# A change to a kernel

A Trainium2 kernel in Tile. Each change is traced through the code before it is run; then its result is given, and at the end why.

## The inputs

From the reference program:

~~~python
D_MODEL = 1024
BATCH = 1
SEQ = 512
DEPTH = 1
HEAD_DIM = 64
SWA_HEADS = 8
SWA_KV_HEADS = 2
SWA_WINDOW = 128
DSA_HEADS = 8
DSA_KV_RANK = 128
IDX_HEADS = 8
IDX_DIM = 64
IDX_TOPK_MAX = 256
DSA_QBLOCK = 128
REL_BUCKETS = 32
REL_MAX_DIST = 128
N_SELF_HEADS = SWA_HEADS + DSA_HEADS
MEM_LEN = 256
MEM_HEADS = 4
MEM_HEAD_DIM = D_MODEL // MEM_HEADS
D_FF = 4 * D_MODEL
DN_ALPHA = (2.0 * DEPTH) ** 0.25
DN_BETA = (8.0 * DEPTH) ** -0.25
LN_EPS = 1e-5
NEG_INF = -1e30
IN_SPLITS = (SWA_HEADS * HEAD_DIM,
             SWA_KV_HEADS * HEAD_DIM,
             SWA_KV_HEADS * HEAD_DIM,
             DSA_HEADS * HEAD_DIM,
             DSA_KV_RANK,
             IDX_HEADS * IDX_DIM,
             IDX_DIM,
             IDX_HEADS)
D_IN = sum(IN_SPLITS)
MIX_WIDTH = (SWA_HEADS + DSA_HEADS) * HEAD_DIM
DEPTH_2 = 2
NUM_MIXERS = 4
RMS_EPS = 1e-6
ROPE_THETA = 500000.0
ATTN_BLOCK = 128
SSM_D_INNER = 2 * D_MODEL
SSM_HEAD_DIM = 64
SSM_D_STATE = 128
SSM_N_GROUPS = 8
def setup_inputs(seed=0):
    out = dict(first_inputs(seed))
    for name, value in second_inputs(seed + 1).items():
        if name != "x":
            out[name + "_2"] = value
    return out
def setup_inputs(seed=0):
    import zlib
    import numpy as np
    out = dict(_drawn_inputs(seed))
    spreads = {}
    factors = {'ln_emb_b': 3.269,
     'b_in': 5.532,
     'swa_sinks': 8.0,
     'dsa_kv_norm_g': 7.299,
     'idx_k_ln_g': 5.038,
     'idx_k_ln_b': 8.0,
     'b_o': 4.535,
     'ln1_b': 3.667,
     'xa_bq': 8.0,
     'xa_bkv': 7.695,
     'xa_bo': 4.431,
     'ln2_b': 3.874,
     'b_up': 7.208,
     'b_down': 5.194,
     'ln3_b': 3.869,
     'final_norm_w_2': 2.852,
     'ssm_conv_b_2': 2.93,
     'ssm_D_2': 6.553,
     'ssm_norm_w_2': 3.889,
     'mla_q_norm_w_2': 8.0,
     'mla_kv_norm_w_2': 8.0}
    for name, (base, spread) in spreads.items():
        noise = np.random.default_rng([zlib.crc32(name.encode()), seed]).standard_normal(out[name].shape)
        drawn = base * np.exp(spread * noise) if base else spread * noise
        out[name] = __import__('jax').numpy.asarray(drawn.astype(out[name].dtype))
    for name, factor in factors.items():
        out[name] = (out[name] * factor).astype(out[name].dtype)
    return out
~~~

## The kernel

This version passes the check below. Parts that the changes do not touch are left out, as marked.

~~~python
import math
from contextlib import ExitStack
import concourse.bass as bass
import concourse.tile as tile
from concourse import mybir
F32 = mybir.dt.float32
F32R = mybir.dt.float32r
AF = mybir.ActivationFunctionType
ALU = mybir.AluOpType
AX = mybir.AxisListType
P = 128
T = 512
D = 1024
NT = T // P
NEG = -1e30
BR = 64
ALPHA = 2.0 ** 0.25
def f32(ap):
    return ap.bitcast(F32)
class Net:
    def __init__(self, ctx, tc, a):
        self.ctx, self.tc, self.nc, self.a = ctx, tc, tc.nc, a
        self.wp = ctx.enter_context(tc.tile_pool(name="wp", bufs=1))
        self.cp = ctx.enter_context(tc.tile_pool(name="cp", bufs=1))
        self.n = 0
        self.sums = {}
        self.late = []
        self.psx = ctx.enter_context(ExitStack())
        self.banks(acc=4, mm=4)
        self.rctx = ExitStack()
        self.consts()
    def nm(self, s):
        self.n += 1
        return f"{s}_{self.n}"
    def defer(self, f):
        self.late.append(f)
    def flush(self, keep=0, n=99):
        while len(self.late) > keep and n > 0:
            self.late.pop(0)()
            n -= 1
    def banks(self, **tags):
        self.psx.close()
        self.ps = self.psx.enter_context(self.tc.tile_pool(name=self.nm("ps"), bufs=1, space=bass.MemoryType.PSUM, reuse_waits="tile"))
        self.tags = tags
    def bank(self, tag):
        return self.ps.tile([P, 512], F32, tag=tag, name=self.nm(tag), bufs=self.tags[tag])
    def acc(self):
        return self.bank("acc")
    def mm(self):
        return self.bank("mm")
    def pool(self, name, side=None):
        return self.tc.tile_pool(name=name, bufs=1, side=side, reuse_waits="tile")
    def load(self, pool, name, shape, key=None, ap=None, bufs=1, tag=None, eng=None):
        t = pool.tile(shape, F32, tag=tag or name, name=self.nm(name), bufs=bufs)
        (eng or self.nc.scalar).dma_start(t, self.a[key or name] if ap is None else ap)
        return t
    def bcast(self, pool, key, n, bufs=1, tag=None, eng=None):
        return self.load(pool, key, [P, n], ap=self.a[key].partition_broadcast(P), bufs=bufs, tag=tag, eng=eng)
    def consts(self):
        nc = self.nc
        self.ident = self.load(self.cp, "ident", [P, P])
        self.identr = self.cp.tile([P, P], F32R, tag="identr", name="identr")
        nc.vector.tensor_copy(self.identr, self.ident)
        self.mhalf = self.cp.tile([P, 16], F32, tag="mhalf", name="mhalf")
        nc.vector.memset(self.mhalf, -0.5)
        self.eps = {}
        for e in (1e-5, 1e-6):
            self.eps[e] = self.cp.tile([P, 1], F32, tag=f"eps{e}", name=self.nm("eps"))
            nc.vector.memset(self.eps[e], 4 * e)
        t = self.cp.tile([P, 1], F32, name="root")
        nc.scalar.activation(t, self.eps[1e-5], AF.Sqrt)
    def rsq(self, v, n):
        self.nc.gpsimd.tensor_tensor(v, v, self.mhalf[:, :n], op=ALU.pow)
    def nrstd(self, pool, v, n, eps):
        nc = self.nc
        y = pool.tile([P, 2], F32, tag="nr", name=self.nm("nr"), bufs=4)
        y0, y1 = y[:, 0:1], y[:, 1:2]
        nc.scalar.activation(y0, v, AF.Sqrt, scale=4.0 / n, bias=self.eps[eps])
        nc.vector.tensor_scalar(v, v, 4.0 / n, 4.0 * eps, op0=ALU.mult, op1=ALU.add)
        nc.vector.reciprocal(y0, y0)
        nc.vector.scalar_tensor_tensor(y1, y0, v, y0, op0=ALU.mult, op1=ALU.mult)
        nc.vector.scalar_tensor_tensor(v, y1, -3.0, y0, op0=ALU.add, op1=ALU.mult)
    def nbcast(self, pool, key, n, eng=None):
        t = self.bcast(pool, key, n, eng=eng)
        self.nc.gpsimd.tensor_scalar(t, t, -1.0, 1.0, op0=ALU.mult, op1=ALU.mult)
        return t
    def wload(self, ap, n=1024, shape=None, leng=None):
        nc = self.nc
        raw = self.wp.tile([P, 1024], F32, tag="wraw", name=self.nm("wraw"), bufs=3)
        h = self.wp.tile([P, 1024], F32R, tag="wh", name=self.nm("wh"), bufs=5)
        l = self.wp.tile([P, 1024], F32R, tag="wl", name=self.nm("wl"), bufs=5)
        nc.sync.dma_start(raw[:, :n], ap)
        nc.scalar.activation(h[:, :n], raw[:, :n], AF.Copy)
        for o in range(0, n, 512):
            e = slice(o, min(n, o + 512))
            (leng or nc.gpsimd).tensor_tensor(l[:, e], raw[:, e], f32(h[:, e]), op=ALU.subtract)
        return h, l
    def mm3(self, out, aH, aL, bH, bL, first, last):
        mm = self.nc.tensor.matmul
        mm(out, aH, bH, start=first, stop=False, skip_group_check=True)
        mm(out, aH, bL, start=False, stop=False, skip_group_check=True)
        mm(out, aL, bH, start=False, stop=last, skip_group_check=True)
    def split(self, H, L, src, scale=None, bias=None, leng=None):
        nc = self.nc
        if bias is not None and scale is not None:
            raise ValueError
        if bias is not None:
            nc.scalar.activation(H, src, AF.Identity, bias=bias)
            nc.vector.scalar_tensor_tensor(L, src, bias, f32(H), op0=ALU.add, op1=ALU.subtract)
        elif scale is not None:
            nc.scalar.activation(H, src, AF.Copy, scale=scale)
            nc.vector.scalar_tensor_tensor(L, src, scale, f32(H), op0=ALU.mult, op1=ALU.subtract)
        else:
            nc.scalar.activation(H, src, AF.Copy)
            (leng or nc.vector).tensor_tensor(L, src, f32(H), op=ALU.subtract)
    def split_g(self, H, L, src, F, bias):
        nc = self.nc
        nc.scalar.activation(H, src, AF.Identity, bias=bias)
        nc.scalar.activation(F, src, AF.Identity, bias=bias)
        nc.gpsimd.tensor_tensor(L, F, f32(H), op=ALU.subtract)
    def gemm_s(self, aps, X, evac, ntok=T, pre=(), tags=("mm",), load=None):
        XH, XL = X
        for i, ps in enumerate(pre):
            evac(i, ps[:, :ntok])
        for i in range(len(pre), len(aps)):
            wh, wl = (load or self.wload)(aps[i])
            ps = self.bank(tags[i % len(tags)])
            for k in range(8):
                c = slice(k * P, (k + 1) * P)
                self.mm3(ps[:, :ntok], wh[:, c], wl[:, c], XH[:, k, :ntok], XL[:, k, :ntok], k == 0, k == 7)
            evac(i, ps[:, :ntok])
            self.flush(n=1)
    def gemm_lead(self, aps, X, tags):
        XH, XL = X
        W = [self.wload(ap) for ap in aps]
# ... lines 136 to 145 left out
    def gemm_m(self, aps, nk, X, evac, nhs=2, nt=NT, tail=4, leng=None):
        XH, XL = X
        nc2 = nk // 2
        for nh in range(nhs):
# ... lines 150 to 162 left out
            if tl:
                W = [self.wload(aps[nh * nc2 + c], leng=leng) for c in range(nc2 - tl, nc2)]
# ... lines 165 to 173 left out
    def gemm_q(self, aps, nk, X, evac, tag="mm", tags=()):
        XH, XL = X
# ... lines 176 to 179 left out
        def part(ps, qs, ts, W):
            first = True
            for y, qn in enumerate(qs):
                for k in range(nk):
                    wh, wl = W[y * n4 + k // 4]
                    n = slice((k % 4) * 256, (k % 4) * 256 + 256)
                    for i, t in enumerate(ts):
                        q = slice(t * P, (t + 1) * P)
                        o = (y + i) * 256
                        self.mm3(ps[:, o:o + 256], XH[:, k, q], XL[:, k, q], wh[:, n], wl[:, n], first, k == nk - 1)
                        first = False
        for qn in range(4 - tq):
            W = [self.wload(aps[qn * n4 + c]) for c in range(n4)]
# ... lines 193 to 197 left out
        W = [self.wload(aps[(4 - tq) * n4 + c]) for c in range(tq * n4)]
# ... lines 199 to 203 left out
    def ln_part(self, pool, t, r, ps, cs):
        if cs.start == 0:
            self.sums[t] = (pool.tile([P, 4], F32, tag="lnsum", name=self.nm("lnsum"), bufs=4), [])
        sm, parts = self.sums[t]
        i = len(parts)
        parts.append(cs)
        self.nc.vector.tensor_tensor_reduce(out=r[:, cs], in0=ps, in1=r[:, cs], scale=1.0, scalar=0.0, op0=ALU.add, op1=ALU.add, accum_out=sm[:, i:i + 1])
    def ln_finish(self, pool, t, r, g, b, eps=1e-5):
        nc = self.nc
        sm, parts = self.sums.pop(t)
        nm = pool.tile([P, 1], F32, tag="lnmu", name=self.nm("lnmu"), bufs=4)
        va = pool.tile([P, 1], F32, tag="lnvar", name=self.nm("lnvar"), bufs=4)
        jk = pool.tile([P, D], F32, tag="jk", name=self.nm("jk"), bufs=1)
        nc.vector.tensor_reduce(out=nm, in_=sm[:, :len(parts)], axis=AX.X, op=ALU.add)
        nc.vector.tensor_scalar_mul(nm, nm, -1.0 / D)
        nc.scalar.activation(jk, r, AF.Square, bias=nm, accum_out=va)
        self.nrstd(pool, va, D, eps)
        nc.vector.scalar_tensor_tensor(r, r, nm, g, op0=ALU.add, op1=ALU.mult)
        nc.vector.scalar_tensor_tensor(r, r, va, b, op0=ALU.mult, op1=ALU.add)
    def xpose(self, y, XT, t, nk=8, k0=0, tag="mm"):
        nc = self.nc
        q = slice(t * P, (t + 1) * P)
        for kb in range(0, nk, 4):
            m = min(4, nk - kb)
            ps = self.bank(tag)
            for k in range(m):
                nc.tensor.transpose(ps[:, k * P:(k + 1) * P], y[:, (kb + k) * P:(kb + k + 1) * P], self.ident)
            s = ps[:, :m * P].rearrange("p (k c) -> p k c", c=P)
            ks = slice(k0 + kb, k0 + kb + m)
            self.split(XT[0][:, ks, q], XT[1][:, ks, q], s)
    def pair(self, pool, shape, name, bufs=1, tag=None):
        tag = tag or name
        return (pool.tile(shape, F32R, tag=tag + "H", name=self.nm(name + "H"), bufs=bufs),
                pool.tile(shape, F32R, tag=tag + "L", name=self.nm(name + "L"), bufs=bufs))
    def block1(self, dbg):
        nc, a = self.nc, self.a
        ctx = self.sub = ExitStack()
        R = self.R = self.ctx.enter_context(self.pool("R"))
        self.dram = self.ctx.enter_context(self.tc.tile_pool(name="dram", bufs=1, space=bass.MemoryType.DRAM))
        self.hd = [self.dram.tile([P, D], F32, name=f"hd{t}") for t in range(NT)]
# ... lines 244 to 252 left out
        W = [wk(0)]
# ... lines 254 to 265 left out
        for t in range(NT):
            r = res[t]
            st = lnp.tile([P, 2, 6], F32, tag="st", name=self.nm("st"), bufs=2)
            mv = lnp.tile([P, 2], F32, tag="mv", name=self.nm("mv"), bufs=2)
# ... lines 270 to 281 left out
        dp = ctx.enter_context(self.tc.tile_pool(name="dp", bufs=1, space=bass.MemoryType.DRAM))
        usd = dp.tile([8, BR, 384], F32, name="usd")
        udd = dp.tile([8, BR, 640], F32, name="udd")
# ... lines 285 to 291 left out
        masks = {n: ap.tile([P, (n + 1) * P], F32R, name=f"mk{n}") for n in range(1, NT)}
        snk = self.bcast(ap, "swa_sinks", 8)
        iw = ap.tile([P, NT, 8], F32, name="iw")
# ... lines 295 to 307 left out
        ms = [ap.tile([P, 328], F32, tag="ms", name=self.nm("ms"), bufs=4) for _ in range(NT)]
# ... lines 309 to 318 left out
        cf = ap.tile([P, NT, P], F32, name="cf")
        ikf = ap.tile([P, NT, P], F32, name="ikf")
        ssq = ap.tile([P, NT], F32, name="ssq")
        junk = ap.tile([P, P], F32, name="junk")
        for v in vp:
            nc.gpsimd.memset(f32(v), 0.0)
        st = ap.tile([P, NT, 6], F32, name="ikst")
        mv = ap.tile([P, NT, 2], F32, name="ikmv")
# ... lines 327 to 339 left out
        ikr = ap.tile([P, NT], F32, name="ikr")
# ... lines 341 to 348 left out
        def ev_iq(i, ps):
            L = self.mp.tile([P, T], F32R, tag="vo", name=self.nm("ql"), bufs=2)
            for x, lo in zip(iq, (0, 64)):
                b = slice(lo, lo + 64)
                nc.scalar.activation(x[b, i, :], ps[b], AF.Identity, bias=bs[b, i:i + 1])
                nc.vector.scalar_tensor_tensor(L[b], ps[b], bs[b, i:i + 1], f32(x[b, i, :]), op0=ALU.add, op1=ALU.subtract)
            for x, lo in zip(iq, (0, 64)):
                nc.sync.dma_start(f32(x[64 - lo:128 - lo, i, :]), f32(L[lo:lo + 64]))
        def ev(i, ps):
            if i < 4:
                return ev_iq(i, ps)
            H, L = [None, ka, (x[:, i - 5, :] for x in qa), (x[:, i - 9, :] for x in qb)][0 if i < 4 else 1 if i < 5 else 2 if i < 9 else 3]
            if 4 <= i < 9:
                F = self.mp.tile([P, T], F32, tag="vo", name=self.nm("qf"), bufs=2)
                self.split_g(H, L, ps, F, bs[:, i:i + 1])
            else:
                self.split(H, L, ps, bias=bs[:, i:i + 1])
# ... lines 366 to 377 left out
        for n in range(1, NT):
            w = (n + 1) * P
            q = slice(n * P, (n + 1) * P)
            sc = scs[n] = tk.tile([P, w], F32, name=f"sc{n}")
            for h in range(8):
# ... lines 383 to 387 left out
                rl = self.mp.tile([P, 512], F32, tag="vo", name=self.nm("rl"), bufs=2)
# ... lines 389 to 394 left out
        def rnd():
            for n in range(1, NT):
                m8 = tk.tile([P, 8], F32, tag="m8", name=self.nm("m8"), bufs=4)
                nc.vector.max(out=m8, in_=scs[n])
                nc.vector.match_replace(out=scs[n], in_to_replace=m8, in_values=scs[n], imm_value=-3e38)
        for i in range(16):
            rnd() if i < 3 else self.defer(rnd)
        def mask():
            for n in range(1, NT):
                nc.vector.tensor_scalar(masks[n], scs[n], -2e38, NEG, op0=ALU.is_gt, op1=ALU.mult)
# ... lines 405 to 423 left out
        def proj(h):
            half = slice((h % 2) * 64, (h % 2) * 64 + 64)
            uc = slice((h // 2) * P, (h // 2 + 1) * P)
            bt = dq.tile([P, 512], F32, tag="bB", name=self.nm("bB"), bufs=1)
            self.bias_tile(bt, udd, h, 640, 512)
            ps = self.mm()
            self.mm3(ps, ukH[half, uc], ukL[half, uc], qb[0][half, h // 2, :], qb[1][half, h // 2, :], True, True)
            ql = self.pair(dq, [P, T], "ql", bufs=2)
            self.split(ql[0], ql[1], ps, scale=0.125)
            st[h] = (bt, ql)
        def scores(h, n):
            bt, ql = st[h]
            w = (n + 1) * P
            return self.probs(dq, lambda ps: self.dsa_scores(ql, cT, masks, n, ps, w), w, bt[:, 512 - w:], 1.0, bufs=4)
        def out(h, PT):
            po = self.bank("pv")
            self.attn_pv(po, cM, PT, slice(0, P))
            ol = self.pair(sp, [P, T], "ol", bufs=2)
            self.split(ol[0], ol[1], po)
            if h % 2 == 0:
                st["o"] = self.bank("uv")
            uv = slice(h * P, (h + 1) * P)
            self.mm3(st["o"], uvH[:, uv], uvL[:, uv], ol[0], ol[1], h % 2 == 0, h % 2 == 1)
            if h % 2 == 1:
                self.split(mix[0][:, 4 + h // 2, :], mix[1][:, 4 + h // 2, :], st["o"])
# ... lines 449 to 462 left out
    def res_tiles(self, ctx, load=False):
        pool = ctx.enter_context(self.pool(self.nm("res")))
        res = [pool.tile([P, D], F32, name=self.nm("res")) for _ in range(NT)]
        if load:
            for t in range(NT):
                self.nc.scalar.dma_start(res[t], self.hd[t])
        return res
# ... lines 470 to 475 left out
            def ev(t, cs, ps, last):
                r = self.res[t]
                self.ln_part(lnp, t, r, ps, cs)
                if last:
                    self.ln_finish(lnp, t, r, g, b)
                    self.defer(lambda: self.xpose(r, xt, t, tag="tr"))
# ... lines 482 to 487 left out
    def mem_load(self, ctx, rp):
        nc, a = self.nc, self.a
        mp = self.mp = ctx.enter_context(self.pool("mem", "right"))
        self.kd = self.dram.tile([P, 2048], F32, name="kd")
        self.vd = self.dram.tile([P, 2048], F32, name="vd")
        mt = self.mt = self.pair(mp, [P, 8, 256], "mt")
        def memT(i):
            raw = rp.tile([P, 1024], F32, tag="mraw", name=self.nm("mraw"), bufs=2)
            nc.sync.dma_start(raw, a["memT"][:, i * 1024:(i + 1) * 1024])
            d = [x[:, i * 4:(i + 1) * 4, :].rearrange("p k t -> p (k t)") for x in mt]
            self.split(d[0], d[1], raw, leng=nc.gpsimd if i else None)
        return memT
    def mem_k(self, W, wk):
        nc, a, mp = self.nc, self.a, self.mp
        def evk(i, ps):
            o = mp.tile([P, 256], F32, tag="ko", name=self.nm("ko"), bufs=3)
            nc.scalar.activation(o, ps, AF.Identity, bias=self.kb[:, i:i + 1])
            nc.sync.dma_start(self.kd[:, i * 256:(i + 1) * 256], o)
        self.gemm_s(range(8), self.mt, evk, ntok=256, tags=("acc",), load=lambda i: W[i] if i < len(W) else wk(i))
    def mem_v(self):
        nc, a, mp = self.nc, self.a, self.mp
        def evv(t, nh, ps):
            o = mp.tile([P, 512], F32, tag="vo", name=self.nm("vo"), bufs=2)
            nc.vector.tensor_tensor(o, ps, self.vb[:, nh * 512:nh * 512 + 512], op=ALU.add)
            nc.sync.dma_start(self.vd[:, t * 1024 + nh * 512:t * 1024 + nh * 512 + 512], o)
        self.gemm_m([a["xa_wv"][i] for i in range(8)], 8, self.mt, evv, nt=2, tail=0)
    def block1b(self, dbg):
# ... lines 515 to 518 left out
        for i, src in enumerate((self.kd, self.vd)):
            for j in range(2):
                raw = xp.tile([P, 1024], F32, tag="kvraw", name=self.nm("kvraw"), bufs=2)
# ... lines 522 to 528 left out
        def evq(i, ps):
            self.split(qT[0][:, i, :], qT[1][:, i, :], ps, bias=bq[:, i:i + 1])
# ... lines 531 to 534 left out
        def scores(h):
            S = xp.tile([P, 4, 256], F32, tag="S", name=self.nm("S"), bufs=2)
            mx = xp.tile([P, 4], F32, tag="mx", name=self.nm("mx"), bufs=3)
            den = xp.tile([P, 4], F32, tag="den", name=self.nm("den"), bufs=3)
            for n0 in (0, 2):
# ... lines 540 to 547 left out
                for n in (n0, n0 + 1):
                    nc.scalar.activation(S[:, n, :], ps[:, (n - n0) * 256:(n - n0) * 256 + 256], AF.Exp, bias=mx[:, n:n + 1], scale=1.0 / 16, accum_out=den[:, n:n + 1])
                nc.vector.reciprocal(den[:, n0:n0 + 2], den[:, n0:n0 + 2])
                for n in (n0, n0 + 1):
                    nc.gpsimd.tensor_scalar(S[:, n, :], S[:, n, :], den[:, n:n + 1], 1.0, op0=ALU.mult, op1=ALU.mult)
            return S
        S = scores(0)
        self.gemm_s([a["xa_wq"][i] for i in range(6, 8)], self.xt, lambda i, ps: evq(i + 6, ps))
        ao = self.pair(self.Rb, [P, 8, T], "xb")
        for h in range(4):
            nS = scores(h + 1) if h < 3 else None
            PT = []
# ... lines 560 to 572 left out
            S = nS
# ... lines 574 to 586 left out
        for hf in range(2):
            fT = [self.pair(self.Rb, [P, 8, T], "xb"), self.pair(self.Rc, [P, 4096], "xc")]
            fT[1] = [x.rearrange("p (k t) -> p k t", t=T) for x in fT[1]]
            def evu(i, ps):
                r = fp.tile([P, T], F32, tag="rl", name=self.nm("rl"), bufs=2)
                m = hf * 16 + i
                nc.scalar.activation(r, ps, AF.Relu, bias=bu[:, m:m + 1])
                nc.vector.tensor_tensor(r, r, r, op=ALU.mult)
                f = fT[i // 8]
                self.split(f[0][:, i % 8, :], f[1][:, i % 8, :], r)
# ... lines 597 to 603 left out
            def evd(t, nh, ps):
                r = self.res[t]
                hs = slice(nh * 512, nh * 512 + 512)
                if hf == 0:
                    nc.vector.tensor_tensor(r[:, hs], ps, r[:, hs], op=ALU.add)
                else:
                    self.ln_part(fp, t, r, ps, hs)
                if hf == 1 and nh == 1:
                    self.ln_finish(fp, t, r, g, b)
                    nc.sync.dma_start(self.hd[t], r)
                    un = self.rms(fp, r, nw)
                    self.defer(lambda: self.xpose(un, u, t))
            F = [_Cat([f[x][:, k, :] for f in fT for k in range(8)]) for x in range(2)]
            self.gemm_m([a["w_down"][hf * 16 + i] for i in range(16)], 16, F, evd, tail=4 if hf else 0)
        self.u = u
        W = self.gate0_w()
# ... lines 620 to 626 left out
    def rms(self, pool, r, w, ss=None, out=None):
        nc = self.nc
        un = pool.tile([P, D], F32, tag="un", name=self.nm("un"), bufs=2)
        if ss is None:
            ss = pool.tile([P, 1], F32, tag="ss", name=self.nm("ss"), bufs=4)
            nc.scalar.activation(un, r, AF.Square, accum_out=ss)
        self.nrstd(pool, ss, D, 1e-6)
        for i, h in enumerate((slice(0, D),) if out is None else (slice(0, 512), slice(512, D))):
            nc.vector.scalar_tensor_tensor(un[:, h], r[:, h], ss, w[:, h], op0=ALU.mult, op1=ALU.mult)
            if out is not None:
                (nc.sync, nc.scalar)[i].dma_start(out[:, h], un[:, h])
        return un
    def rms_part(self, pool, t, r, ps, cs, last):
        nc = self.nc
        if cs.start == 0:
            self.sums[t] = (pool.tile([P, 4], F32, tag="sq", name=self.nm("sq"), bufs=4), [])
# ... lines 643 to 646 left out
        jk = pool.tile([P, 256], F32, tag="jk", name=self.nm("jk"), bufs=1)
        nc.scalar.activation(jk, r[:, cs], AF.Square, accum_out=sm[:, i:i + 1])
        if last:
            ss = pool.tile([P, 1], F32, tag="ss", name=self.nm("ss"), bufs=4)
            nc.vector.tensor_reduce(out=ss, in_=sm, axis=AX.X, op=ALU.add)
            return ss
    def swa(self, c2, mix, qa, ka, vp, snk, usd, fill):
        nc = self.nc
        sp = c2.enter_context(self.pool("swa"))
        nsnk = sp.tile([P, 8], F32, name="nsnk")
        nc.vector.tensor_scalar_mul(nsnk, snk, -1.0)
        heads = [(pr, kv) for pr in range(4) for kv in range(2)]
        def scores(pr, kv):
            h = pr + 4 * kv
            half = slice(kv * 64, kv * 64 + 64)
            bt = sp.tile([P, 256], F32, tag="bA", name=self.nm("bA"), bufs=2)
            self.bias_tile(bt, usd, h, 384, 256)
            Ss = []
            for n0 in (0, 2):
                ps = self.bank("sc")
                S = sp.tile([P, 2, 256], F32, tag="S", name=self.nm("S"), bufs=4)
                mx = sp.tile([P, 2], F32, tag="mx", name=self.nm("mx"), bufs=4)
                den = sp.tile([P, 2], F32, tag="den", name=self.nm("den"), bufs=4)
                es = sp.tile([P, 2], F32, tag="es", name=self.nm("es"), bufs=4)
# ... lines 671 to 677 left out
                for i in range(2):
                    lo = 0 if n0 + i else P
                    nc.vector.tensor_tensor_reduce(out=S[:, i, lo:], in0=ps[:, i * 256 + lo:i * 256 + 256], in1=bt[:, lo:], scale=-0.125, scalar=nsnk[:, h:h + 1], op0=ALU.add, op1=ALU.min, accum_out=mx[:, i:i + 1])
                    nc.scalar.activation(S[:, i, lo:], S[:, i, lo:], AF.Exp, bias=mx[:, i:i + 1], scale=-1.0, accum_out=den[:, i:i + 1])
                nc.scalar.activation(es, mx, AF.Exp, bias=snk[:, h:h + 1])
                nc.vector.tensor_tensor(den, den, es, op=ALU.add)
                nc.vector.reciprocal(den, den)
# ... lines 685 to 689 left out
        S = scores(*heads[0])
        for x, (pr, kv) in enumerate(heads):
# ... lines 692 to 694 left out
            PT = self.pair(sp, [P, 896], "PTA", bufs=2)
# ... lines 696 to 712 left out
            S = nS
    def rows_load(self, ap):
        return (self.load(ap, "bk_swa", [32, 384]), self.load(ap, "bk_dsa", [32, 640]), self.load(ap, "ng_swa", [8, 384]),
                self.load(ap, "ng_dsa", [8, 640]), self.load(ap, "rel_bias", [32, 16]))
    def bias_tile(self, bt, ud, h, n, w):
        for lo in range(0, P, BR):
            self.nc.scalar.dma_start(bt[lo:lo + BR], bass.AP(ud.tensor, ud.offset + h * BR * n + 127 - lo, [[n - 1, BR], [1, w]]))
    def bias_rows(self, ap, rows, usd, udd):
# ... lines 721 to 726 left out
        for lo, hi in ((0, 512), (512, 640)):
            ps = self.mm()
            nc.tensor.matmul(ps[0:8, 0:hi - lo], rb[:, 8:16], bkd[:, lo:hi], start=True, stop=True)
            nc.vector.tensor_tensor(ud[:, lo:hi], ps[0:8, 0:hi - lo], ngd[:, lo:hi], op=ALU.add)
        nc.scalar.dma_start(usd, us.unsqueeze(1).to_broadcast([8, BR, 384]))
        nc.scalar.dma_start(udd, ud.unsqueeze(1).to_broadcast([8, BR, 640]))
    def dsa_scores(self, ql, cT, masks, n, ps, w):
        q = slice(n * P, (n + 1) * P)
        if n:
            self.nc.tensor.matmul(ps[:, :w], self.identr, masks[n][:, :w], start=True, stop=False, skip_group_check=True)
        self.mm3(ps[:, :w], ql[0][:, q], ql[1][:, q], cT[0][:, :w], cT[1][:, :w], n == 0, True)
    def probs(self, sp, scores, w, bias, scale, bufs=6):
# ... lines 739 to 741 left out
        S = sp.tile([P, 512], F32, tag="S", name=self.nm("S"), bufs=bufs)
        mx = sp.tile([P, 1], F32, tag="mx", name=self.nm("mx"), bufs=8)
        den = sp.tile([P, 1], F32, tag="den", name=self.nm("den"), bufs=8)
        s = S[:, :w]
        nc.vector.tensor_tensor_reduce(out=s, in0=ps[:, :w], in1=bias, scale=-scale, scalar=3e38, op0=ALU.add, op1=ALU.min, accum_out=mx)
        nc.scalar.activation(s, s, AF.Exp, bias=mx, scale=-1.0, accum_out=den)
        nc.vector.reciprocal(den, den)
        nc.gpsimd.tensor_scalar(s, s, den, 1.0, op0=ALU.mult, op1=ALU.mult)
        return S
    def probs_t(self, S, n, PT):
        w = (n + 1) * P
        pt = self.bank("tr")
        for j in range(n + 1):
            c = slice(j * P, (j + 1) * P)
            self.nc.tensor.transpose(pt[:, c], S[:, c], self.ident)
        d = []
        for x in PT:
            b = x[:, n * P:(n + 1) * P]
            d.append(b if n == 0 else bass.AP(b.tensor, b.offset, [b.ap[0], [384, n + 1], [1, P]]))
        self.split(d[0], d[1], pt[:, :w] if n == 0 else pt[:, :w].rearrange("p (j c) -> p j c", c=P))
    def attn_pipeline(self, sp, nh, proj, scores, out):
        proj(0)
        S = [scores(0, n) for n in range(NT)]
        for h in range(nh):
            PT = self.pair(sp, [P, 1664], "PT", bufs=2)
# ... lines 767 to 774 left out
            S = nS
    def attn_pv(self, po, V, PT, vs):
        for j in range(NT):
            o = slice(j * 512, j * 384 + 512)
            self.mm3(po[:, j * P:], V[0][:, j, vs], V[1][:, j, vs], PT[0][:, o], PT[1][:, o], j == 0, j == 3)
    def block2a(self, dbg):
        nc, a, u = self.nc, self.a, self.u
        self.rcc.close()
        ctx = self.sub = ExitStack()
        hp = ctx.enter_context(self.pool("ssmc"))
        tri = self.load(hp, "tri", [P, P])
        dt = hp.tile([P, NT, 32], F32, name="dt")
        acum = hp.tile([P, NT, 32], F32, name="acum")
        ea = hp.tile([P, NT, 32], F32, name="ea")
        wde = hp.tile([P, NT, 32], F32, name="wde")
        dec = hp.tile([P, NT, 32], F32, name="dec")
        acd = self.dram.tile([P, P], F32, name="acd")
        cw = self.load(hp, "conv_w", [P, 32, 4])
        cb = self.load(hp, "conv_b", [P, 32])
        nwg = self.load(hp, "ssm_norm_w", [P, 16])
        nc.gpsimd.tensor_scalar(cw, cw, 0.5, 1.0, op0=ALU.mult, op1=ALU.mult)
        nc.gpsimd.tensor_scalar(cb, cb, 0.5, 1.0, op0=ALU.mult, op1=ALU.mult)
        yp = self.pair(self.Rb, [P, 8, T], "xb")
        yT = [f32(x) for x in yp]
        Y = []
# ... lines 800 to 802 left out
        G = [{"xbc": [], "zs": []} for _ in range(9)]
        def conv(g, i, ps):
            m = 4 * g + i
            o = gp.tile([P, T], F32, tag="xbc", name=self.nm("xbc"), bufs=5)
            nc.scalar.activation(o, ps, AF.Identity, bias=cb[:, m:m + 1], scale=cw[:, m, 3:4])
            for j in range(1, 4):
                nc.vector.scalar_tensor_tensor(o[:, j:], ps[:, :T - j], cw[:, m, 3 - j:4 - j], o[:, j:], op0=ALU.mult, op1=ALU.add)
            th = gp.tile([P, T], F32, tag="th", name=self.nm("th"), bufs=1)
            nc.scalar.activation(th, o, AF.Tanh)
            nc.vector.scalar_tensor_tensor(o, th, 1.0, o, op0=ALU.add, op1=ALU.mult)
            G[g]["xbc"].append(o)
        def proj(g, i):
            if g < 8:
                self.gemm_s([a["ssm_xbc"][4 * g + i]], u, lambda _, ps: conv(g, i, ps))
        def gate(g, tp):
# ... lines 818 to 828 left out
            z = gp.tile([P, 2, 256], F32, tag="zs", name=self.nm("zs"), bufs=4)
            pz = pz.rearrange("p (t c) -> p t c", c=256)
            nc.scalar.activation(z, pz, AF.Tanh, scale=0.5)
            nc.vector.scalar_tensor_tensor(z, z, 1.0, pz, op0=ALU.add, op1=ALU.mult)
            G[g]["zs"].append(z)
        def prep(g):
# ... lines 835 to 840 left out
            BT = self.pair(gp, [P, T], "BT", bufs=1)
            CT = d["CT"] = self.pair(gp, [P, T], "CT", bufs=2)
# ... lines 843 to 848 left out
            cbm = d["cbm"] = gp.tile([P, NT, P], F32, tag="cbm", name=self.nm("cbm"), bufs=2)
            nc.vector.tensor_tensor(cbm, ps.rearrange("p (c t) -> p c t", t=P), tri.unsqueeze(1).to_broadcast([P, NT, P]), op=ALU.mult)
            ps = self.bank("px")
            for c in range(3):
# ... lines 853 to 855 left out
            xk = gp.tile([P, NT, 256], F32, tag="xk", name=self.nm("xk"), bufs=1)
            for tp in range(2):
                px = self.bank("px")
                for m in range(4):
                    nc.tensor.transpose(px[:, m * P:(m + 1) * P], xbc[2 + m % 2][:, (2 * tp + m // 2) * P:(2 * tp + m // 2 + 1) * P], self.ident)
                nc.scalar.activation(xk[:, 2 * tp:2 * tp + 2, :], px.rearrange("p (t c) -> p t c", c=256), AF.Copy)
            bc = lambda v, n: v[:, :n, hs].unsqueeze(3).to_broadcast([P, n, 4, 64])
            xd = gp.tile([P, NT, 256], F32, tag="xd", name=self.nm("xd"), bufs=1)
            XX = d["X"] = gp.tile([P, NT, 2, 256], F32R, tag="X", name=self.nm("X"), bufs=1)
            for tp in range(2):
                t2 = slice(2 * tp, 2 * tp + 2)
                nc.vector.tensor_tensor(v4(xd[:, t2, :]), v4(xk[:, t2, :]), dt[:, t2, hs].unsqueeze(3).to_broadcast([P, 2, 4, 64]), op=ALU.mult)
                self.split(XX[:, t2, 0, :], XX[:, t2, 1, :], xd[:, t2, :])
            xw = gp.tile([P, NT, 256], F32, tag="xd", name=self.nm("xw"), bufs=1)
            W = d["W"] = self.pair(gp, [P, 3, 256], "W", bufs=1)
            nc.gpsimd.tensor_tensor(v4(xw[:, 0:3, :]), v4(xk[:, 0:3, :]), bc(wde, 3), op=ALU.mult)
            self.split(W[0], W[1], xw[:, 0:3, :])
            y0 = d["y0"] = gp.tile([P, NT, 256], F32, tag="y0", name=self.nm("y0"), bufs=1)
            nc.gpsimd.tensor_tensor(v4(y0), v4(xk), dsk.unsqueeze(1).unsqueeze(3).to_broadcast([P, NT, 4, 64]), op=ALU.mult)
        def core(g, c):
            d = G[g]
            XX, W, CT, Bt = d["X"], d["W"], d["CT"], d["Bt"]
            hs = slice(4 * g, 4 * g + 4)
            q = slice(c * P, (c + 1) * P)
            ch = lambda v: v[:, c, hs].unsqueeze(2).to_broadcast([P, 4, 64])
            Dm = gp.tile([P, 4, P], F32, tag="Dm", name=self.nm("Dm"), bufs=3)
            nc.scalar.dma_start(Dm, acd[c * 32 + 4 * g:c * 32 + 4 * g + 4, :].partition_broadcast(P))
            for h in range(4):
                nc.vector.tensor_scalar(Dm[:, h, :], Dm[:, h, :], acum[:, c, 4 * g + h:4 * g + h + 1], 0.0, op0=ALU.subtract, op1=ALU.min)
            nc.scalar.activation(Dm, Dm, AF.Exp)
            nc.vector.tensor_tensor(Dm, Dm, d["cbm"][:, c, :].unsqueeze(1).to_broadcast([P, 4, P]), op=ALU.mult)
            M = self.pair(gp, [P, 4, P], "M", bufs=2)
            self.split(M[0], M[1], Dm)
            py = self.bank("py")
            if c:
                E = self.pair(gp, [P, 256], "E", bufs=2)
# ... lines 892 to 899 left out
            if c < NT - 1:
                pst = self.bank("px")
                self.mm3(pst[:, :256], Bt[0][:, q], Bt[1][:, q], W[0][:, c, :], W[1][:, c, :], True, True)
                sn = gp.tile([P, 256], F32, tag="st", name=self.nm("st"), bufs=2)
# ... lines 904 to 913 left out
            if c:
                yo = gp.tile([P, 256], F32, tag="yo", name=self.nm("yo"), bufs=1)
# ... lines 916 to 918 left out
            ss = gp.tile([P, 1], F32, tag="gss", name=self.nm("gss"), bufs=4)
            sqj = gp.tile([P, 256], F32, tag="yo", name=self.nm("sqj"), bufs=1)
            nc.scalar.activation(sqj, y, AF.Square, accum_out=ss)
            nc.vector.tensor_scalar(ss, ss, 1.0 / 256, 4e-6, op0=ALU.mult, op1=ALU.add)
            self.rsq(ss, 1)
            nc.vector.tensor_scalar_mul(y, y, ss)
            def tr():
                pt = self.bank("px")
                for i in range(2):
                    nc.tensor.transpose(pt[:, i * P:(i + 1) * P], y[:, i * P:(i + 1) * P], self.ident)
                k = (2 * g) % 8
                src = pt[:, :256].rearrange("p (k c) -> p k c", c=P)
                if g == 7:
                    for i in range(2):
                        self.split(*[x[:, q] for x in Y[k + 8 + i]], src[:, i, :], scale=nwg[:, k + 8 + i:k + 9 + i])
                    return
                dst = yT[g // 4][:, k:k + 2, q]
                if g < 4:
                    nc.scalar.activation(dst, src, AF.Copy)
                else:
                    ys = y.rearrange("p (k c) -> p k c", c=P)
                    nc.scalar.activation(ys, src, AF.Copy)
                    nc.sync.dma_start(dst, ys)
            d[f"tr{c}"] = tr
        self.banks(mm=3, px=3, py=1, po=1)
        self.ssm_dt(gp, G[0]["zs"], dt, acum, ea, wde, dec, tri, acd)
        for i, ps in enumerate(self.pre):
            conv(0, i, ps)
# ... lines 947 to 949 left out
        def split_first():
            yd = self.pair(self.R, [P, 8, T], "xa")
            for k in range(8):
                Y.append([x[:, k, :] for x in yd])
                self.split(*Y[k], yT[0][:, k, :], scale=nwg[:, k:k + 1])
            H1 = self.Rb.tile([P, 8, T], F32R, tag="xbH", name=self.nm("xbH"), bufs=1)
            for k in range(8):
                Y.append([H1[:, k, :], yp[1][:, k, :]])
        def split_second():
            for k in range(8, 14):
                self.split(*Y[k], yT[1][:, k - 8, :], scale=nwg[:, k:k + 1])
        for g in range(8):
            if g == 7:
# ... lines 963 to 985 left out
        Y = [_Cat([y[x] for y in Y]) for x in range(2)]
# ... lines 987 to 989 left out
        def evo(t, cs, ps, last):
            ss = self.rms_part(jp, t, res[t], ps, cs, last)
            if last:
                nc.sync.dma_start(self.hd[t], res[t])
                un = self.rms(jp, res[t], nw, ss)
                self.defer(lambda: self.xpose(un, xt, t, tag="px"))
        self.gemm_q([a["ssm_out"][i] for i in range(16)], 16, Y, evo, tags=('mm', 'mm', 'py'))
# ... lines 997 to 1001 left out
    def gate0_w(self):
        return [self.wload(self.a["ssm_z0"][:, c * 864:c * 864 + nk * 288], n=nk * 288) for c, nk in enumerate((3, 3, 2))]
    def gate0(self, ps, W, t):
        u = self.u
        q = slice(t * P, (t + 1) * P)
        for k in range(8):
            wh, wl = W[k // 3]
            n = slice((k % 3) * 288, (k % 3) * 288 + 288)
            self.mm3(ps[:, :288], u[0][:, k, q], u[1][:, k, q], wh[:, n], wl[:, n], k == 0, k == 7)
        return ps
    def ssm_gate0(self, gp, v, db, zs):
        nc = self.nc
        W = self.gate0_w()
        for t in range(NT):
            ps = self.zpre[t] if t < len(self.zpre) else self.gate0(self.bank("px"), W, t)
            if t % 2 == 0:
                zs.append(gp.tile([P, 2, 256], F32, tag="zs", name=self.nm("zs"), bufs=4))
            z = zs[-1][:, t % 2, :]
            nc.vector.tensor_tensor(v[:, t, :], ps[:, 256:288], db, op=ALU.add)
            nc.scalar.activation(z, ps[:, :256], AF.Tanh, scale=0.5)
            nc.vector.scalar_tensor_tensor(z, z, 1.0, ps[:, :256], op0=ALU.add, op1=ALU.mult)
    def ssm_dt(self, gp, zs, dt, acum, ea, wde, dec, tri, acd):
        nc, a, u = self.nc, self.a, self.u
        scr = gp.tile([P, NT, 256], F32, tag="y0", name=self.nm("dts"), bufs=1).rearrange("p t c -> p (t c)")
# ... lines 1026 to 1029 left out
        nc.scalar.dma_start(na, a["ssm_A_log"].partition_broadcast(P))
        bc = lambda v: v.unsqueeze(1).to_broadcast([P, NT, 32])
        nc.scalar.activation(na, na, AF.Exp)
        nc.vector.tensor_scalar_mul(na, na, -1.0)
        v, e, z, z2, q = [t3(x) for x in sl[:5]]
        self.ssm_gate0(gp, v, db, zs)
        nc.vector.scalar_tensor_tensor(e, v, -1.0, v, op0=ALU.mult, op1=ALU.min)
        nc.scalar.activation(e, e, AF.Exp)
        nc.vector.tensor_scalar_add(z, e, 2.0)
        nc.vector.reciprocal(z, z)
# ... lines 1040 to 1047 left out
        nc.vector.tensor_tensor(v, dt, bc(na), op=ALU.mult)
        self.defer(lambda: self.ssm_cum(sl, v, dt, acum, ea, wde, dec, tri, acd))
    def ssm_cum(self, sl, v, dt, acum, ea, wde, dec, tri, acd):
        nc, a = self.nc, self.a
        ps = self.bank("py")
        nc.tensor.matmul(ps[:, :P], tri, v.rearrange("p t h -> p (t h)"), start=True, stop=True)
        acf = acum.rearrange("p t h -> p (t h)")
        nc.scalar.activation(acf, ps[:, :P], AF.Copy)
        nc.scalar.activation(ea, acum, AF.Exp)
        sel = sl[6]
        nc.scalar.dma_start(sel, a["lastrow"])
        def rest():
            pt = self.bank("py")
            nc.tensor.transpose(pt[:, :P], acf, self.ident)
            at = sl[5]
            nc.vector.tensor_copy(at, pt[:, :P])
            nc.sync.dma_start(acd, at)
            ps = self.bank("po")
            nc.tensor.matmul(ps[:, :P], sel, acf, start=True, stop=True)
            pe = ps[:, :P].rearrange("p (t h) -> p t h", h=32)
            nc.scalar.activation(dec, pe, AF.Exp)
            nc.vector.tensor_tensor(wde, pe, acum, op=ALU.subtract)
            nc.scalar.activation(wde, wde, AF.Exp)
            nc.vector.tensor_tensor(wde, wde, dt, op=ALU.mult)
        self.defer(rest)
    def block2b(self, dbg):
# ... lines 1074 to 1082 left out
        zd = self.dram.tile([P, 16, T], F32, name="zd")
        with self.pool("mlain") as ip, self.pool("mlaz", "right") as zp:
            def evz(i, ps):
                z = zp.tile([P, T], F32, tag="z", name=self.nm("z"), bufs=3)
                nc.scalar.activation(z, ps, AF.Silu)
                nc.sync.dma_start(zd[:, i, :], z)
# ... lines 1089 to 1100 left out
            krf = ip.tile([P, NT, P], F32, name="krf")
            for t in range(NT):
                p1, p2 = accs[t], acc2[t // 2][:, (t % 2) * 256:(t % 2) * 256 + 256]
                cn = ip.tile([P, 640], F32, tag="cn", name=self.nm("cn"), bufs=4)
                ss = ip.tile([P, 2], F32, tag="css", name=self.nm("css"), bufs=4)
                nc.scalar.activation(cn[:, :384], p1[:, :384], AF.Square, accum_out=ss[:, 0:1])
                nc.scalar.activation(cn[:, 384:], p2, AF.Square, accum_out=ss[:, 1:2])
                nc.vector.tensor_scalar(ss[:, 0:1], ss[:, 0:1], 1.0 / 384, 1e-6, op0=ALU.mult, op1=ALU.add)
                nc.vector.tensor_scalar(ss[:, 1:2], ss[:, 1:2], 1.0 / 256, 1e-6, op0=ALU.mult, op1=ALU.add)
                self.rsq(ss, 2)
                nc.vector.scalar_tensor_tensor(cn[:, :384], p1[:, :384], ss[:, 0:1], qw, op0=ALU.mult, op1=ALU.mult)
                nc.vector.scalar_tensor_tensor(cn[:, 384:], p2, ss[:, 1:2], kw, op0=ALU.mult, op1=ALU.mult)
                kx = ip.tile([P, 64], F32, tag="kx", name=self.nm("kx"), bufs=2)
                nc.scalar.activation(kx, p1[:, 384:448], AF.Copy)
                self.rope(ip, krf[:, t, 0:64].unsqueeze(1), kx.unsqueeze(1), cs[:, t:t + 1, :], sn[:, t:t + 1, :], 1)
                nc.vector.tensor_copy(krf[:, t, 64:128], krf[:, t, 0:64])
                def tr(cn=cn, t=t):
                    self.xpose(cn[:, :384], cq, t, nk=3, tag="acc")
                    self.xpose(cn[:, 384:], ckv, t, nk=2, tag="acc")
                self.defer(tr)
            def trk():
                ps = self.acc()
                for t in range(NT):
                    nc.tensor.transpose(ps[:, t * P:(t + 1) * P], krf[:, t, :], self.ident)
                for x in kr:
                    nc.scalar.activation(x, ps, AF.Copy)
                nc.vector.tensor_tensor(kr[1][64:, :], ps[64:], f32(kr[1][64:, :]), op=ALU.subtract)
            self.defer(trk)
            self.gemm_s([a["mla_z"][i] for i in range(4, 16)], u, lambda i, ps: evz(i + 4, ps))
# ... lines 1130 to 1133 left out
        VV = self.pair(self.Rb, [P, 8, T], "xb")
        self.banks(sc=2, tr=2, pv=2, mm=2)
        sc = 192.0 ** -0.5
        hp = ctx.enter_context(self.pool("mlah"))
        st = {}
        def rotq(b):
            wh, wl = self.wload(a["mla_qr"][b], n=768)
            st["qr", b] = [VV[hh // 2][:, 4 + 2 * (b % 2) + hh % 2, :] for hh in range(4)]
            def stack(ro, t):
                q = slice(t * P, (t + 1) * P)
                ps = self.bank("tr")
                for hh in range(4):
                    nc.tensor.transpose(ps[:, hh * P:(hh + 1) * P], ro[:, hh, :, :], self.ident)
                for i, x in enumerate(VV):
                    sl = slice(4 + 2 * (b % 2), 6 + 2 * (b % 2))
                    s2 = ps[:, i * 256:i * 256 + 256].rearrange("p (h t) -> p h t", t=P)
                    nc.scalar.activation(x[:, sl, q], s2, AF.Copy)
                    nc.vector.tensor_tensor(x[0:64, sl, q], s2[0:64], f32(x[0:64, sl, q]), op=ALU.subtract)
            for tp in range(2):
                pq = self.bank("mm" if b else "pv")
# ... lines 1154 to 1159 left out
                for i in range(2):
                    t = 2 * tp + i
                    src = pq[:, i * 256:i * 256 + 256].rearrange("p (h d) -> p h d", d=64)
                    ro = hp.tile([P, 4, 2, 64], F32, tag="ro", name=self.nm("ro"), bufs=2)
                    self.rope(hp, ro[:, :, 0, :], src, cs[:, t:t + 1, :].to_broadcast([P, 4, 32]), sn[:, t:t + 1, :].to_broadcast([P, 4, 32]), 4)
                    nc.gpsimd.tensor_copy(ro[:, :, 1, :], ro[:, :, 0, :])
                    self.defer(lambda ro=ro, t=t: stack(ro, t))
        def proj(h):
# ... lines 1168 to 1172 left out
            if hh % 2 == 0:
# ... lines 1174 to 1177 left out
                V = [x[:, 2 * vb:2 * vb + 2, :].rearrange("p a (b c) -> p (a b) c", c=256) for x in VV]
# ... lines 1179 to 1189 left out
            zt = hp.tile([P, T], F32, tag="zt", name=self.nm("zt"), bufs=2)
            nc.scalar.dma_start(zt, zd[:, h, :])
            ps = self.mm()
            for k in range(3):
                c = slice((hh % 2) * 384 + k * P, (hh % 2) * 384 + (k + 1) * P)
                self.mm3(ps, qh[:, c], ql[:, c], cq[0][:, k, :], cq[1][:, k, :], k == 0, k == 2)
            qn = self.pair(hp, [P, T], "qn", bufs=2)
            self.split(qn[0], qn[1], ps)
            ps = self.mm()
            for k in range(2):
                c = slice((hh % 2) * 256 + k * P, (hh % 2) * 256 + (k + 1) * P)
                self.mm3(ps, kh[:, c], kl[:, c], ckv[0][:, k, :], ckv[1][:, k, :], k == 0, k == 1)
            kn = self.pair(hp, [P, T], "kn", bufs=2)
            self.split(kn[0], kn[1], ps)
            self.flush()
# ... lines 1205 to 1207 left out
        def scores(h, n):
            qn, kn, _, _, qr = st[h]
            w = (n + 1) * P
            q = slice(n * P, (n + 1) * P)
            def mms(ps):
                self.mm3(ps[:, :w], qn[0][:, q], qn[1][:, q], kn[0][:, :w], kn[1][:, :w], True, False)
                nc.tensor.matmul(ps[:, :w], qr[:, q], kr[1][:, :w], start=False, stop=False, skip_group_check=True)
                nc.tensor.matmul(ps[:, :w], qr[64:, q], kr[0][64:, :w], start=False, stop=True, skip_group_check=True)
            return self.probs(hp, mms, w, dmask[:, 512 - w:], sc)
        def out(h, PT):
            _, _, zt, V, _ = st[h]
            po = self.bank("pv")
            self.attn_pv(po, V, PT, slice((h % 2) * P, (h % 2 + 1) * P))
            if h < 8:
                nc.vector.tensor_tensor(oT[0][:, h, :], po, zt, op=ALU.mult)
            else:
                nc.vector.tensor_tensor(zt, po, zt, op=ALU.mult)
                nc.sync.dma_start(oT[1][:, h - 8, :], zt)
        self.attn_pipeline(hp, 16, proj, scores, out)
        ctx.close()
        free = (0, 1, 4, 5, 2, 3, 6, 7)
        O = self.split_out(op, lambda k: [x[:, free[k], :] for x in VV], self.R, "xaH")
# ... lines 1230 to 1232 left out
        def evo(t, cs, ps, last):
            ss = self.rms_part(jp, t, res[t], ps, cs, last)
            if last:
                self.rms(jp, res[t], nw, ss, out=self.out[t * P:(t + 1) * P, :])
        self.gemm_q([a["mla_out"][i] for i in range(16)], 16, O, evo, tags=('mm', 'mm', 'sc', 'sc'))
    def split_out(self, src, dst, pool, tag, scale=None):
        S = [f32(x) for x in src]
        H1 = None
        H, L = [], []
        for k in range(16):
            if k < 8:
                h, l = dst(k)
            else:
                if H1 is None:
                    H1 = pool.tile([P, 8, T], F32R, tag=tag, name=self.nm(tag), bufs=1)
                h, l = H1[:, k - 8, :], src[1][:, k - 8, :]
            self.split(h, l, S[k // 8][:, k % 8, :], scale=None if scale is None else scale[:, k:k + 1])
            H.append(h)
            L.append(l)
        return _Cat(H), _Cat(L)
    def rope(self, pool, out, x, cs, sn, nh):
        nc = self.nc
        t = pool.tile([P, nh, 32], F32, tag=f"rt{nh}", name=self.nm("rt"), bufs=2)
        t2 = pool.tile([P, nh, 32], F32, tag=f"rt{nh}", name=self.nm("rt"), bufs=2)
        x1, x2 = x[:, :, 0:32], x[:, :, 32:64]
        nc.vector.tensor_tensor(t, x2, sn, op=ALU.mult)
        nc.vector.tensor_tensor(out[:, :, 0:32], x1, cs, op=ALU.mult)
        nc.vector.tensor_tensor(out[:, :, 0:32], out[:, :, 0:32], t, op=ALU.subtract)
        nc.vector.tensor_tensor(t2, x1, sn, op=ALU.mult)
        nc.vector.tensor_tensor(out[:, :, 32:64], x2, cs, op=ALU.mult)
        nc.vector.tensor_tensor(out[:, :, 32:64], out[:, :, 32:64], t2, op=ALU.add)
class _Cat:
    def __init__(self, parts):
        self.parts = parts
    def __getitem__(self, i):
        p, k, q = i
        return self.parts[k][p, q]
# ... lines 1270 to 1291 left out
    def bucket(n):
        n = np.maximum(n, 0)
        nf = np.maximum(n, 1).astype(np.float32)
        large = 16 + (np.log(nf / np.float32(16)) / np.float32(math.log(8.0)) * np.float32(16)).astype(np.int32)
        return np.where(n < 16, n, np.minimum(large, 31))
# ... lines 1297 to 1368 left out
def s_tiles(w):
    import numpy as np
    K, M = w.shape
    return np.ascontiguousarray(w.reshape(K // P, P, M // P, P).transpose(2, 1, 0, 3).reshape(M // P, P, K))
def m_tiles(w):
    import numpy as np
    K, N = w.shape
    return np.ascontiguousarray(w.reshape(K // 256, 2, P, N // 512, 512).transpose(3, 0, 2, 1, 4).reshape(N // 512 * (K // 256), P, 1024))
STOPS = {"block1": ("win", "swa", "dsa", "ln1"), "block1b": ("ln2", "ffn"), "block2a": ("ssm",)}
def q_tiles(w):
    import numpy as np
    K, N = w.shape
    return np.ascontiguousarray(w.reshape(K // 512, 4, P, N // 256, 256).transpose(3, 0, 2, 1, 4).reshape(N // 256 * (K // 512), P, 1024))
def build(tc, a, out, dbg=None, stop=None):
    with ExitStack() as ctx:
        n = Net(ctx, tc, a)
        n.stop = stop
        dbg = {} if dbg is None else dbg
        n.out = out
        for f in (n.block1, n.block1b, n.block2a, n.block2b):
            f(dbg)
            n.sub.close()
            if stop in STOPS.get(f.__name__, ()):
                n.rctx.close()
                return
def kernel(**inputs):
    import concourse.bacc as _bacc
    import concourse.tile as _tile
    from concourse.bass_utils import run_bass_kernel_spmd as _run
    arrays = {"in_" + k: v for k, v in host(inputs).items()}
    nc = _bacc.Bacc("TRN2", target_bir_lowering=False, num_devices=1)
    aps = {k[3:]: nc.dram_tensor(k, v.shape, F32, kind="ExternalInput").ap() for k, v in arrays.items()}
    out = nc.dram_tensor("out_0_dram", [T, D], F32, kind="ExternalOutput").ap()
    with _tile.TileContext(nc, schedule_with_timeline_sim=True) as tc:
        build(tc, aps, out)
    r = _run(nc, [arrays], core_ids=[0])
    return r.results[0]["out_0_dram"].reshape(1, T, D)
~~~

## The check

Each version is built for the chip and then run in the instruction-level simulator with its race detector on. The run must end, and the outputs must be finite and agree with the reference within bounds. A version can fail by a data race, a semaphore race, a deadlock, NaN or inf, wrong values, a read of memory that it has not written, or a refusal by the build. The simulator fills memory that was never written with NaN and refuses most reads of bytes that still belong to an earlier tile. Tile gives a tile its slot at its first write; tiles of one tag take their slots in the order in which the code first writes them, while other ready work may be reordered; a deadlock over slots is found when the kernel is built.

## Change 1, to the kernel above

~~~diff
--- before.py
+++ after.py
@@ -785,6 +785,7 @@
         tri = self.load(hp, "tri", [P, P])
         dt = hp.tile([P, NT, 32], F32, name="dt")
         acum = hp.tile([P, NT, 32], F32, name="acum")
+        nacum = self.nacum = hp.tile([P, NT, 32], F32, name="nacum")
         ea = hp.tile([P, NT, 32], F32, name="ea")
         wde = hp.tile([P, NT, 32], F32, name="wde")
         dec = hp.tile([P, NT, 32], F32, name="dec")
@@ -881,9 +882,8 @@
             Dm = gp.tile([P, 4, P], F32, tag="Dm", name=self.nm("Dm"), bufs=3)
             nc.scalar.dma_start(Dm, acd[c * 32 + 4 * g:c * 32 + 4 * g + 4, :].partition_broadcast(P))
             for h in range(4):
-                nc.vector.tensor_scalar(Dm[:, h, :], Dm[:, h, :], acum[:, c, 4 * g + h:4 * g + h + 1], 0.0, op0=ALU.subtract, op1=ALU.min)
-            nc.scalar.activation(Dm, Dm, AF.Exp)
-            nc.vector.tensor_tensor(Dm, Dm, d["cbm"][:, c, :].unsqueeze(1).to_broadcast([P, 4, P]), op=ALU.mult)
+                nc.scalar.activation(Dm[:, h, :], Dm[:, h, :], AF.Exp, bias=nacum[:, c, 4 * g + h:4 * g + h + 1])
+            nc.vector.scalar_tensor_tensor(Dm, Dm, 1.0, d["cbm"][:, c, :].unsqueeze(1).to_broadcast([P, 4, P]), op0=ALU.min, op1=ALU.mult)
             M = self.pair(gp, [P, 4, P], "M", bufs=2)
             self.split(M[0], M[1], Dm)
             py = self.bank("py")
@@ -921,7 +921,7 @@
             nc.scalar.activation(sqj, y, AF.Square, accum_out=ss)
             nc.vector.tensor_scalar(ss, ss, 1.0 / 256, 4e-6, op0=ALU.mult, op1=ALU.add)
             self.rsq(ss, 1)
-            nc.vector.tensor_scalar_mul(y, y, ss)
+            nc.scalar.activation(y, y, AF.Copy, scale=ss)
             def tr():
                 pt = self.bank("px")
                 for i in range(2):
@@ -1054,6 +1054,7 @@
         acf = acum.rearrange("p t h -> p (t h)")
         nc.scalar.activation(acf, ps[:, :P], AF.Copy)
         nc.scalar.activation(ea, acum, AF.Exp)
+        nc.vector.tensor_scalar_mul(self.nacum, acum, -1.0)
         sel = sl[6]
         nc.scalar.dma_start(sel, a["lastrow"])
         def rest():
~~~

### Trace

1. The hunks in order.
 - `block2a`: new tile `nacum`, pool `hp` ("ssmc"), [P, 4, 32] F32, 512 bytes per partition, also kept as `self.nacum`.
 - `core`, decay: four VectorE subtract-and-min-0 instructions and one whole-tile `AF.Exp` become four ScalarE Exps with `bias=nacum[...]`. The mask product becomes `scalar_tensor_tensor` with `min` 1.0. Tiles `Dm`, `cbm` and `nacum` are involved.
 - `core`, norm: scaling `y` by `ss` moves from VectorE to a ScalarE Copy.
 - `ssm_cum`: VectorE writes `self.nacum` as `acum` times -1.

2. Who writes `nacum` before the first read? `nc.vector.tensor_scalar_mul(self.nacum, acum, -1.0)` follows the `acf` copy that fills all 128 columns of `acum`. It covers the whole tile. The attribute is set at the top of `block2a`, before `ssm_dt` defers `ssm_cum`. `acd` is written by `rest`, which `ssm_cum` itself defers. Any trace order that puts `rest` before the Dm load also puts the `nacum` write before it. The flush before core lies partly in omitted lines, but the old read of `acum` needed that same callback. Tile supplies the wait from VectorE to ScalarE.

3. Are the indices right? For g=0, c=0, h=0 the bias is `nacum[:, 0, 0:1]`. For g=4, c=2, h=1 it is column 17 of chunk 2. For g=7, c=3, h=3 it is column 31 of chunk 3. The DMA reads rows c*32+4g to c*32+4g+3 of `acd`, respectively 0-3, 80-83 and 124-127. These match the transposed `acum` ordering. The argument of Exp is acum[t] - acum[s], with s the partition and t the free index.

4. Are the operands legal? The bias is [P, 1] F32 in SBUF, and the Trainium skill's ScalarE page allows pointer operands for scale and bias. `scale=ss` with Copy has the same form as `split` with `scale=nwg[...]`. The `scalar_tensor_tensor` has two SBUF tensors starting at partition 0, [P,4,128] against a stepped-zero broadcast already used in `tensor_tensor`. These close on shape and memory.

5. Do in-place writes and slots hold? Each head Exp reads and writes only its own 128 columns of `Dm`; the product then reads all four and `split` reads the result. `Dm` keeps bufs=3 and gains no other holder. `y` is rewritten by ScalarE after `rsq` on GpSimd has written `ss`, and `tr` reads `y` later; Tile orders both by tile access. Growth of 512 bytes cannot be totalled against omitted allocations.

6. What values reach Exp? Formerly `op0=ALU.subtract, op1=ALU.min` with 0.0 held the argument at or below zero. Now the full difference enters Exp. `v = dt * na` with `na = -exp(A_log)`, and `tri` accumulates it down the chunk, so `acum` decreases. `dt` is built from softplus pieces and is positive. Where t < s, acum[t] - acum[s] is a positive sum of up to 127 terms dt*exp(A_log).

7. Can that pass the fp32 limit for exp, about 88.7? It needs a mean dt*exp(A_log) of about 0.70 per token over 127 tokens. A decay rate of 16 needs a mean dt of only 0.044; a rate of 1 needs 0.70, about softplus(0). The draws of `ssm_A_log` and the dt bias are not printed, so certainty is unavailable. Among 32 heads and 4 chunks, at least one head reaching this is plausible. The corner s=127, t=0 is the first candidate.

8. Does the later min repair it? Arithmetically, min(inf, 1.0) is 1.0, and times the zero of `cbm` for t < s gives 0. For t >= s the argument is nonpositive, the exponential is at most 1 up to rounding, and min leaves the wanted decay. Thus final values would agree. However, the ScalarE instruction has already stored +inf in `Dm`, and the next instruction reads it. An inf on the way is a failure class even though the output would be finite.

9. Remaining places: `ea`, `wde` and `dec` are unchanged exponentials of nonpositive quantities. The ScalarE scaling of `y` gives the same product. No PSUM bank, manual semaphore or DRAM access is added.

10. No race, slot cycle or illegal operand follows from the changed lines. The riskiest access is the unclamped Exp into `Dm`; the clamp arrives one instruction late. If masked positions exceed 88.7, infinity appears in `core` before any output exists. The likely forecast is an intermediate inf, with a sizeable chance that the drawn decay rates stay small or that the intermediate is tolerated and the min hides it.

Verdict before the run: it produces NaN or inf (chance of passing: 42 in 100).

### Result

The version produced NaN or inf.

~~~text
NonfiniteError: dt.float32@Dm_1342_8229_set:[[512, 128], [1, 128]]_acted has 1415 nonfinite elements, 8.636474609375%
~~~

## Trying a fix

Step 8 found this: 1415 elements of `Dm_1342`, 8.636% of the 128 by 128 written by one head's Exp (`[512, 128], [1, 128]`), are nonfinite. The limit must come before Exp: capping the row at `acum` keeps the bias form and bounds the sum by zero.

~~~diff
--- before.py
+++ after.py
@@ -882,4 +882,5 @@
             Dm = gp.tile([P, 4, P], F32, tag="Dm", name=self.nm("Dm"), bufs=3)
             nc.scalar.dma_start(Dm, acd[c * 32 + 4 * g:c * 32 + 4 * g + 4, :].partition_broadcast(P))
+            nc.vector.tensor_tensor(Dm, Dm, acum[:, c, hs].unsqueeze(2).to_broadcast([P, 4, P]), op=ALU.min)
             for h in range(4):
                 nc.scalar.activation(Dm[:, h, :], Dm[:, h, :], AF.Exp, bias=nacum[:, c, 4 * g + h:4 * g + h + 1])
~~~

With `min(acum[t], acum[s])` in `Dm`, adding `nacum[s]` gives at most zero, so Exp stays at or below about 1 and cannot overflow. Wanted positions keep their values. The new operand uses the stepped-zero form of `ch`, starts at partition 0 and takes no space. One VectorE instruction per `core` call is added. What remains open is whether a second fault in the scaled Copy of `y` or in the 512-byte `nacum` was hidden; both look sound. Chance of passing: 90 in 100.

The patched version passed the check.

The run confirms that capping `Dm` at `acum` before Exp cures the overflow, with the bias form, `nacum` and the ScalarE scaling of `y` kept; these passed together, none alone, and the patched version was not run on a chip. It takes back a small part of the change: the decay has two whole-tile VectorE instructions where the change left one and the kernel before it had five VectorE instructions. The later `min` with 1.0 is now likely redundant. No printed line needs the same mend.

## Why change 1 failed

The check rejects nonfinite elements in what this Exp produces, so finite output of the kernel is not enough. Before the change, `op0=ALU.subtract, op1=ALU.min` against 0.0 stood ahead of Exp and protected it.

On a chip, by the code's arithmetic, min would turn infinity into 1.0 and the masked `cbm` zero would erase it, so likely only the checker objects; not run.

The trace in hindsight. The forecast was right. Steps 6 to 8 decided it, and they hold: unclamped argument, overflow threshold, infinity stored before min.

Step 7 rested on a guess, since the decay rates and dt bias are not printed; 88.7 over 127 is indeed about 0.70. The result settles two doubts: the inputs do overflow, and an infinity that a later min would hide is not tolerated. It does not show the final values of the failing version, which step 8 expected to agree. Step 2 left the order of flush and core partly to omitted lines. The patched version keeps `nacum` and the ScalarE scaling of `y`, so neither brought a fault that this check finds.

To carry over. When a clamp ahead of an exponential is moved behind it, bound the argument over every position computed, masked ones included, because this check rejects an intermediate infinity even where a later min and a zero mask would remove it.
